# A change to a kernel

A Trainium2 kernel in raw Bass. Each change is traced through the code before it is run; then its result is given, and at the end why.

## The inputs

From the reference program:

~~~python
D_MODEL = 2048
BATCH = 1
SEQ = 256
DEPTH = 1
GRID_W = 64
N_MIXERS = 3
NORM_EPS = 1e-6
NEG_INF = -1e30
DA_HEADS = 8
DA_HEAD_DIM = 128
DA_WIDTH = DA_HEADS * 2 * DA_HEAD_DIM
DA_Q_BLOCK = 128
GLA_HEADS = 4
GLA_KEY_DIM = D_MODEL // 2
GLA_VAL_DIM = D_MODEL
GLA_DK = GLA_KEY_DIM // GLA_HEADS
GLA_DV = GLA_VAL_DIM // GLA_HEADS
GLA_GATE_RANK = 16
GLA_TAU = 16.0
GLA_CHUNK = 64
NA_HEADS = 64
NA_HEAD_DIM = 32
NA_WIDTH = NA_HEADS * NA_HEAD_DIM
NA_ROWS = 8
NA_COLS = 16
MOE_GROUPS = 4
MOE_EXPERTS_PER_GROUP = 8
MOE_EXPERTS = MOE_GROUPS * MOE_EXPERTS_PER_GROUP
MOE_TOP_K = 2
MOE_D_FF = 512
MOE_BLOCK = 128
kernel_name = "hybrid_diffattn_gla_natten_hmoe_encoder"
~~~

The reference program's inputs, by name, type and shape:

~~~text
x: float32 [1, 256, 2048]
c: float32 [1, 2048]
ada_w: float32 [1, 2048, 12288]
ada_b: float32 [1, 12288]
norm1_g: float32 [1, 2048]
norm2_g: float32 [1, 2048]
router_g_w: float32 [1, 2048, 4]
router_g_b: float32 [1, 4]
router_e_w: float32 [1, 2048, 32]
router_e_b: float32 [1, 32]
moe_w_gu: float32 [1, 32, 2048, 1024]
moe_w_d: float32 [1, 32, 512, 2048]
da_w_in: float32 [1, 2048, 6144]
da_w_out: float32 [1, 2048, 2048]
da_lam_q1: float32 [1, 128]
da_lam_k1: float32 [1, 128]
da_lam_q2: float32 [1, 128]
da_lam_k2: float32 [1, 128]
da_subln_g: float32 [1, 256]
gla_w_in: float32 [0, 2048, 6176]
gla_gate_w2_f: float32 [0, 16, 1024]
gla_gate_b_f: float32 [0, 1024]
gla_gate_w2_b: float32 [0, 16, 1024]
gla_gate_b_b: float32 [0, 1024]
gla_norm_g: float32 [0, 512]
gla_w_out: float32 [0, 2048, 2048]
na_w_in: float32 [0, 2048, 6144]
na_rpb: float32 [0, 64, 15, 31]
na_w_out: float32 [0, 2048, 2048]
final_g: float32 [2048]
~~~

## The kernel

This version passes the check below. Parts that the changes do not touch are left out, as marked.

~~~python
import math
from contextlib import ExitStack
import concourse.bass as bass
from concourse import mybir
P = 128
T = 256
TT = T // P
D = 2048
KT = D // P
HEADS, HD = 8, 128
VD = 2 * HD
EXPERTS, GROUPS, PER_GROUP = 32, 4, 8
# ... lines 13 to 23 left out
OUT_CH = 8
QKV_CH = 3 * HEADS
MOE_CH0 = QKV_CH + OUT_CH
ADA_BLK = 512
ADA_CH = 4
BIG = 1e30
class Chain:
    def __init__(self, engine, sem):
        self.engine, self.sem, self.base, self.n = engine, sem, 0, 0
# ... lines 33 to 37 left out
        self.before, self.per_turn = self.base + self.n, per_turn
        self.base, self.n = turn * per_turn + self.before, 0
    def end_loop(self, turns):
        assert self.n == self.per_turn, (self.n, self.per_turn)
        self.base, self.n = self.before + turns * self.per_turn, 0
def encoder_layer(nc, x, c, ada_w, ada_b, norm1_g, norm2_g, router_g_w, router_g_b, router_e_w, router_e_b,
# ... lines 44 to 46 left out
    ALU, ACT, AX = mybir.AluOpType, mybir.ActivationFunctionType, mybir.AxisListType
    X = AX.X
    ctx = ExitStack()
    with ctx:
        def sb(name, shape, dt=f32):
            return ctx.enter_context(nc.sbuf_tensor(name, shape, dt))
        def sem(name):
            return ctx.enter_context(nc.semaphore(name))
        ring = sb("ring", [P, RING, CH])
        ada_ring = sb("ada_ring", [P, ADA_CH, 2048])
        region_a = sb("region_a", [P, 4096])
        region_b = sb("region_b", [P, 4096])
        arena = sb("arena", [P, 6656])
        ident = sb("ident", [P, P])
        ones = sb("ones", [P, P])
        before = sb("before", [P, P])
# ... lines 63 to 71 left out
        stat = sb("stat", [P, 48])
        x_tok = region_a[:].rearrange("p (a d) -> p a d", a=TT)
        attn_t = region_a[:].rearrange("p (k t) -> p k t", k=KT)
        y_acc = x_tok
        h_t = region_b[:].rearrange("p (k t) -> p k t", k=KT)
        x_res = region_b[:].rearrange("p (a d) -> p a d", a=TT)
        x1_t = ada_ring[:, 0, 0:1024].rearrange("p (a k t) -> p a k t", a=2, k=2)
# ... lines 79 to 84 stand in the diff
        def carve(start, *shape):
            n = math.prod(shape)
            v = arena[:, start:start + n]
            if len(shape) == 2:
# ... lines 89 to 102 left out
        gate2 = carve(2048, D)
        sel = carve(4096, TT, QUAD, SLOTS)
        sel_w = carve(4352, TT, QUAD, SLOTS)
        sel_t = carve(4608, TT, P)
        hid_s = [carve(4864 + 128 * i, P) for i in range(4)]
        hid_t = carve(5376, FT, SLOTS)
# ... lines 109 to 114 stand in the diff
        chosen = rt[:, 136:200].rearrange("p (a n) -> p a n", a=TT)
        e_log, e_log2, e_hot1, e_hot2 = (rt[:, 200 + 16 * i:216 + 16 * i].rearrange("p (a n) -> p a n", a=TT)
                                         for i in range(4))
        g_hot, rt_exp_in = (rt[:, 264 + 8 * i:272 + 8 * i].rearrange("p (a n) -> p a n", a=TT) for i in range(2))
# ... lines 119 to 123 left out
        psum = ctx.enter_context(nc.psum_tensor("psum", [P, 8, 512], f32))
        B_Q, B_K, B_V, B_S, B_AT, B_O, B_MOD = 0, 1, 2, 3, 5, 6, 7
        EARLY_BANK = (B_Q, B_K, B_V, B_AT, B_O)
        B_LOGIT = 2
        B_G, B_GU, B_HT, B_D = 0, 4, 5, 6
        C_G, N1_G, N2_G, F_G, SUB_G, LAM = 0, 16, 32, 48, 64, 66
        SH1, SC1, G1, SH2, SC2, G2 = (KT * i for i in range(6))
        ssq, rstd = stat[:, 0:2], stat[:, 2:4]
        neg_max = stat[:, 4:8].rearrange("p (a b) -> p a b", a=2)
        den = stat[:, 8:12].rearrange("p (a b) -> p a b", a=2)
        rden = stat[:, 12:16].rearrange("p (a b) -> p a b", a=2)
        neg_lam = stat[:, 16:17]
        lam_tmp = stat[:, 17:21]
        osq, omid = stat[:, 21:23], stat[:, 23:25]
        ssq8 = stat[:, 26:42].rearrange("p (a b) -> p a b", a=2)
        w_loaded = [sem(f"w_loaded{i}") for i in range(RING)]
        w_used = sem("w_used")
        ada_loaded = [sem(f"ada_loaded{i}") for i in range(ADA_CH)]
        ada_used = sem("ada_used")
        vecs_loaded, x_loaded, router_loaded, x_again = map(sem, ("vecs_loaded", "x_loaded", "router_loaded",
                                                                  "x_again"))
        consts_step, consts_ready = sem("consts_step"), sem("consts_ready")
        dist_ready = sem("dist_ready")
        dve_step, act_step = sem("dve_step"), sem("act_step")
        vecs_transposed, cols_ready = sem("vecs_transposed"), sem("cols_ready")
        silu_exp, silu_ready = sem("silu_exp"), sem("silu_ready")
        lam_prod, lam_summed, lam_exp = sem("lam_prod"), sem("lam_summed"), sem("lam_exp")
        x_squared, x_mean, x_root, x_scaled = map(sem, ("x_squared", "x_mean", "x_root", "x_scaled"))
        x_transposed, x_copied = sem("x_transposed"), sem("x_copied")
        mod_summed, mod_ready = sem("mod_summed"), sem("mod_ready")
        h_ready = sem("h_ready")
        qkv_ready = sem("qkv_ready")
        s_done, s_read, max_ready, e_done, a_ready = map(sem, ("s_done", "s_read", "max_ready", "e_done", "a_ready"))
        at_done, at_copied, o_done, o_squared, o_mean, o_root, o_rstd, o_normed, ot_done, ot_copied = map(
            sem, ("at_done", "at_copied", "o_done", "o_squared", "o_mean", "o_root", "o_rstd", "o_normed",
                  "ot_done", "ot_copied"))
# ... lines 160 to 176 stand in the diff
        def w_gu(e):
            return moe_w_gu[0, bass.ds(e, 1), :, :].rearrange("e (k p) n -> p (e k) n", p=P)
        def w_d(e):
# ... lines 180 to 182 left out
        def moe_slot(j):
            return (MOE_CH0 + j) % RING
        def moe_loads(m, j):
            return m + (MOE_CH0 + j) // RING + 1
        block = ctx.enter_context(nc.Block())
        @block.sync
        def _(sp):
# ... lines 190 to 202 left out
            def load_head(h, par):
                for j in range(3):
                    if not isinstance(h, int):
                        sp.wait_ge(w_used, h * 3 + (j - RING + 1))
                    sp.dma_start(slot16(3 * par + j), w_in[:, :, bass.ds(h * VD + D * j, VD)])\
                        .then_inc(w_loaded[3 * par + j], 16)
# ... lines 209 to 244 left out
        def _(gp):
# ... lines 246 to 248 left out
            nc.gpsimd.affine_select(out=ident[:], in_=ident[:], compare_op=ALU.not_equal, fill=1.0, base=0,
                                    pattern=[[-1, P]], channel_multiplier=1).then_inc(consts_ready, 1)
            step.link(nc.gpsimd.memset(before[:], 0.0))
            nc.gpsimd.affine_select(out=before[:], in_=before[:], compare_op=ALU.is_ge, fill=1.0, base=0,
                                    pattern=[[-1, P]], channel_multiplier=1).then_inc(consts_ready, 1)
            nc.gpsimd.iota(slot_no[:], pattern=[[1, SLOTS]], base=1, channel_multiplier=0,
                           allow_small_or_imprecise_dtypes=True).then_inc(consts_ready, 1)
            nc.gpsimd.iota(neg_dist, pattern=[[P, TT], [-1, T]], base=0, channel_multiplier=1,
                           allow_small_or_imprecise_dtypes=True).then_inc(dist_ready, 1)
            def load_ada(b, cols):
                for j in range(ADA_CH):
                    if not (isinstance(b, int) and b == 0):
                        gp.wait_ge(ada_used, b * ADA_CH + (j - ADA_CH + 1))
                    gp.dma_start(ada_ring[:, j, :].rearrange("p (k n) -> p k n", k=4),
                                 w_ada[:, 4 * j:4 * j + 4, bass.ds(cols, ADA_BLK)]).then_inc(ada_loaded[j], 16)
            load_ada(0, 0)
            load_ada(1, D)
            with gp.Fori(1, 4) as m:
                load_ada(m * 2, m * ADA_BLK)
                load_ada(m * 2 + 1, m * ADA_BLK + D)
            with gp.Fori(8, 24) as b:
                load_ada(b, b * ADA_BLK)
            gp.wait_ge(ada_used, 24 * ADA_CH)
            gp.wait_ge(mod_ready, 12)
            nc.gpsimd.tensor_tensor(diag, ident[:].unsqueeze(1).to_broadcast([P, KT, P]),
                                    mod[:, G1:G1 + KT].unsqueeze(2).to_broadcast([P, KT, P]), ALU.mult)\
                .then_inc(diag_ready, 1)
            gp.wait_ge(w_used, QKV_CH)
            gp.dma_start(x_res, x[0].rearrange("(a p) d -> p a d", p=P)).then_inc(x_again, 16)
            gp.wait_ge(gate_spread, 4)
            gp.wait_ge(mod_ready, 24)
# ... lines 280 to 287 stand in the diff
                .then_inc(diag_ready, 1)
        @block.tensor
        def _(pe):
            mm = nc.tensor.matmul
            pe.wait_ge(vecs_loaded, 160)
            pe.wait_ge(consts_ready, 4)
            nc.tensor.transpose(psum[:, B_MOD, 0:70], raw_vecs[0:70, :], ident[0:70, 0:70])\
                .then_inc(vecs_transposed, 1)
            nc.tensor.transpose(psum[:, B_MOD, 128:224], raw_adab[0:96, :], ident[0:96, 0:96])\
                .then_inc(vecs_transposed, 1)
            pe.wait_ge(lam_prod, 1)
            mm(psum[:, B_O, 0:2], ones[:], lam_tmp[:, 0:2], start=True, stop=True).then_inc(lam_summed, 1)
            def sum_mod(b, par):
                pe.wait_ge(ada_used, b * ADA_CH + ADA_CH)
                if isinstance(b, int) and b == 0:
                    pe.wait_ge(cols_ready, 2)
                else:
                    pe.wait_ge(mod_ready, b)
                for j in range(4):
                    last = mm(psum[:, B_MOD, 4 * par + j:4 * par + j + 1], acc[:, par, P * j:P * (j + 1)],
                              ones[:, 0:1], start=True, stop=True)
                last.then_inc(mod_summed, 1)
            sum_mod(0, 0)
            for r in range(8):
# ... lines 312 to 315 left out
                for k in (2 * r, 2 * r + 1):
                    for a in range(TT):
                        at = (k % 2) * T + a * P
                        last = nc.tensor.transpose(psum[:, r % 4, at:at + P], x_tok[:, a, P * k:P * (k + 1)], ident[:])
                last.then_inc(x_transposed, 1)
            sum_mod(1, 1)
            def scores(h, par):
                pe.wait_ge(qkv_ready, h * 3 + 2)
                for a in range(TT):
                    if not (isinstance(h, int) and h == 0):
                        pe.wait_ge(s_read, h * 2 + (a - 1))
                    for i in range(2):
                        last = mm(psum[:, B_S + a, T * i:T * (i + 1)], q_t[:, par, i, P * a:P * (a + 1)],
                                  k_t[:, par, i, :], start=True, stop=True)
                    last.then_inc(s_done, 1)
            def transpose_probs(h):
# ... lines 332 to 335 left out
                for a in range(TT):
                    pe.wait_ge(a_ready, h * 2 + (a + 1))
                    for kk in range(TT):
                        at = (TT * a + kk) * P
                        last = nc.tensor.transpose(psum[:, B_AT, at:at + P], prob[:, a, 0, P * kk:P * (kk + 1)],
                                                   ident[:])
                last.then_inc(at_done, 1)
            def attend(h, par):
# ... lines 344 to 348 left out
                for a in range(TT):
                    for kk in range(TT):
                        last = mm(psum[:, B_O, VD * a:VD * (a + 1)], prob_t[:, a, kk, :], v_tok[:, par, kk, :],
                                  start=kk == 0, stop=kk == TT - 1)
                last.then_inc(o_done, 1)
            def transpose_out(h):
                for a in range(TT):
                    pe.wait_ge(o_normed, h * 2 + (a + 1))
                    for half in range(2):
                        at = half * T + a * P
                        last = nc.tensor.transpose(psum[:, B_AT, at:at + P], o_norm[:, a, P * half:P * (half + 1)],
                                                   ident[:])
                last.then_inc(ot_done, 1)
            def qk_product(h, par, j):
                s = 3 * par + j
                pe.wait_ge(w_loaded[s], w_turn(h, par))
                pe.wait_ge(qkv_ready, h * 3 + (j - 2))
                for i in range(2):
                    for k in range(KT):
                        last = mm(psum[:, B_Q + j, T * i:T * (i + 1)], slot16(s)[:, k, P * i:P * (i + 1)],
                                  h_t[:, k, :], start=k == 0, stop=k == KT - 1)
                last.then_inc(w_used, 1)
            def v_product(h, par):
                s = 3 * par + 2
                pe.wait_ge(w_loaded[s], w_turn(h, par))
                pe.wait_ge(qkv_ready, h * 3)
                for a in range(TT):
                    for k in range(KT):
                        last = mm(psum[:, B_V, VD * a:VD * (a + 1)], h_t[:, k, P * a:P * (a + 1)],
                                  slot16(s)[:, k, :], start=k == 0, stop=k == KT - 1)
# ... lines 379 to 393 stand in the diff
                    pe.wait_ge(w_loaded[n], 16)
                for a in range(2):
                    for k in range(4 * m, 4 * m + 4):
                        w, h = slot16(n), h_t[:, k, :]
                        lhs, rhs = (h[:, P * a:P * (a + 1)], w[:, k, :]) if n == 2 else (w[:, k, P * a:P * (a + 1)], h)
                        last = mm(psum[:, EARLY_BANK[n], T * a:T * (a + 1)], lhs, rhs, start=k == 0 and a == 0,
                                  stop=k == KT - 1, skip_group_check=True)
                if m == 3:
                    last.then_inc(w_used, 1)
            for m in range(3):
                pe.wait_ge(h_ready, m + 1)
                for n in range(5):
                    quarter(n, m)
                    if n == 1:
                        sum_mod(2 * m + 2, 0)
                sum_mod(2 * m + 3, 1)
            pe.wait_ge(h_ready, 4)
            for n in range(4):
                quarter(n, 3)
            scores(0, 0)
# ... lines 414 to 438 stand in the diff
                pe.wait_ge(x1_ready, ch + 1)
                if ch >= 2:
                    pe.wait_ge(x1_copied, ch - 1)
                for k in range(2):
                    for a in range(TT):
                        at = k * T + a * P
                        cols = VD * ch + P * k
                        last = nc.tensor.transpose(psum[:, ch % 2, at:at + P], x_res[:, a, cols:cols + P], ident[:])
                last.then_inc(x1_transposed, 1)
            def add_logits(ch):
                pe.wait_ge(x1_copied, ch + 1)
                if ch == 0:
                    pe.wait_ge(router_scaled, 1)
                for a in range(TT):
                    for k in range(2):
                        last = mm(psum[:, B_LOGIT, 36 * a:36 * (a + 1)], x1_t[:, ch % 2, k, P * a:P * (a + 1)],
                                  router_wa[:, 2 * ch + k, :], start=ch == 0 and a == 0 and k == 0,
                                  stop=ch == OUT_CH - 1 and k == 1, skip_group_check=True)
                last.then_inc(logits_added, 1)
            for ch in range(OUT_CH):
# ... lines 459 to 462 left out
                for a in range(TT):
                    for k in range(KT):
                        last = mm(psum[:, 3 + ch % 4, VD * a:VD * (a + 1)], attn_t[:, k, P * a:P * (a + 1)],
                                  slot16(n % RING)[:, k, :], start=k == 0, stop=k == KT - 1)
                last.then_inc(w_used, 1)
                if ch == 0:
# ... lines 469 to 476 stand in the diff
                    for k in range(KT):
                        last = mm(psum[:, B_MOD, 0:36], mod[:, SH2 + k:SH2 + k + 1].to_broadcast([P, P]),
                                  router_w[:, k, :], start=k == 0, stop=k == KT - 1)
                    last.then_inc(bias_spread, 1)
# ... lines 481 to 487 left out
            pe.wait_ge(assigned, 1)
            mm(psum[:, B_HT, 0:32], before[:], chosen[:, 0, :], start=True, stop=True)
            mm(psum[:, B_HT, 32:64], before[:], chosen[:, 1, :], start=True, stop=False)
# ... lines 491 to 496 stand in the diff
                    pe.wait_ge(ht_copied, g * QUAD)
                for a in range(TT):
# ... lines 499 to 518 stand in the diff
                        if j == 0 and not (first and i == 0):
                            pe.wait_ge(hid_ready, m)
                        for kk in range(4):
                            k = 4 * j + kk
                            for n in range(4):
                                last = mm(psum[32 * n:32 * n + 32, B_GU, 0:256].rearrange("p (a b) -> p a b", a=2),
                                          x_items[:, k, SLOTS * i:SLOTS * (i + 1)], w[:, kk, :, n, :],
                                          start=k == 0, stop=k == KT - 1)
                        if j < 3:
                            last.then_inc(w_used, 1)
                    last.then_inc(w_used, 1)
                    pe.wait_ge(hid_ready, m + 1)
                    if i == 0:
                        pe.wait_ge(selt_copied, g + 1)
                    nc.tensor.transpose(psum[:, B_HT, 0:P], hid_s[3], ident[:]).then_inc(ht_done, 1)
                    pe.wait_ge(ht_copied, m + 1)
                    if not (first and i < 2):
                        pe.wait_ge(o_act, m * 2 - 2)
                        pe.wait_ge(o_dve, m * 2 - 2)
                    for j in (4, 5):
# ... lines 539 to 541 left out
                        for kk in range(2):
                            k = 2 * (j - 4) + kk
                            for n in range(4):
                                last = mm(psum[32 * n:32 * n + 32, B_D + i % 2, :], hid_t[:, k, :], w[:, kk, n, :],
                                          start=k == 0, stop=k == FT - 1)
                        last.then_inc(w_used, 1)
                pe.wait_ge(o_act, g * 2 * QUAD + 2 * QUAD)
                pe.wait_ge(o_dve, g * 2 * QUAD + 2 * QUAD)
# ... lines 550 to 556 stand in the diff
            with pe.Fori(1, MAIN) as g:
                moe_group(g)
            pe.wait_ge(tables_ready, 1)
            extra_groups = pe.value_load(extra_i[0:1, EXTRA:EXTRA + 1], min_val=0, max_val=EXTRA // QUAD)
            with pe.Fori(0, EXTRA // QUAD) as g:
# ... lines 562 to 572 stand in the diff
            act.wait_ge(cols_ready, 1)
            A(silu_c[:], vcols[:, C_G:C_G + KT], ACT.Exp, scale=-1.0).then_inc(silu_exp, 1)
            act.wait_ge(lam_summed, 1)
            A(lam_tmp[:, 2:4], psum[:, B_O, 0:2], ACT.Exp).then_inc(lam_exp, 1)
            act.wait_ge(x_loaded, 16)
            for a in range(TT):
                A(region_b[:, D * a:D * (a + 1)], x_tok[:, a, :], ACT.Square,
                  accum_out=ssq[:, a:a + 1]).then_inc(x_squared, 1)
            act.wait_ge(x_mean, 1)
            A(rstd, rstd, ACT.Sqrt).then_inc(x_root, 1)
            for r in range(8):
                act.wait_ge(x_transposed, r + 1)
                A(region_b[:, 512 * r:512 * (r + 1)], psum[:, r % 4, :], ACT.Copy).then_inc(x_copied, 1)
            def exps(h):
                for a in range(TT):
                    act.wait_ge(max_ready, h * 2 + (a + 1))
                    for i in range(2):
                        A(prob[:, a, i, :], prob[:, a, i, :], ACT.Exp, bias=neg_max[:, a, i:i + 1],
                          accum_out=den[:, a, i:i + 1]).then_inc(e_done, 1)
            def copy_qkv(h, par, j):
                dst = (q_t, k_t, v_tok)[j][:, par, :, :].rearrange("p a b -> p (a b)")
                act.wait_ge(w_used, h * 3 + (j + 1))
                early = isinstance(h, int) and h == 1 and j < 2
                A(dst, psum[:, EARLY_BANK[3 + j] if early else B_Q + j, :], ACT.Copy, scale=HD ** -0.5 if j == 0 else 1.0).then_inc(qkv_ready, 1)
            def copy_probs(h):
                act.wait_ge(at_done, h + 1)
                A(prob_t.rearrange("p a b c -> p (a b c)"), psum[:, B_AT, :], ACT.Copy).then_inc(at_copied, 1)
            def norm_out(h):
                act.wait_ge(o_done, h + 1)
                for a in range(TT):
                    A(o_norm[:, a, :], psum[:, B_O, VD * a:VD * (a + 1)], ACT.Square,
                      accum_out=osq[:, a:a + 1]).then_inc(o_squared, 1)
                act.wait_ge(o_mean, h + 1)
                A(omid, omid, ACT.Sqrt).then_inc(o_root, 1)
                act.wait_ge(o_rstd, h + 1)
                for a in range(TT):
                    A(o_norm[:, a, :], psum[:, B_O, VD * a:VD * (a + 1)], ACT.Copy,
                      scale=omid[:, a:a + 1]).then_inc(o_normed, 1)
            def copy_out(h):
                act.wait_ge(ot_done, h + 1)
                for half in range(2):
                    A(attn_t[:, bass.ds(h * 2 + half, 1), :].rearrange("p a b -> p (a b)"),
                      psum[:, B_AT, T * half:T * (half + 1)], ACT.Copy,
                      scale=vcols[:, SUB_G + half:SUB_G + half + 1]).then_inc(ot_copied, 1)
            def head(h, par):
                exps(h - 1)
                copy_qkv(h, par, 0)
                copy_probs(h - 1)
                copy_qkv(h, par, 1)
                norm_out(h - 1)
                copy_qkv(h, par, 2)
                copy_out(h - 1)
# ... lines 625 to 632 left out
            norm_out(0)
            copy_out(0)
            with act.Fori(1, HEADS // 2) as pair:
# ... lines 636 to 647 stand in the diff
                    if ch + a:
                        act.wait_ge(x1_squared, TT * ch + a)
                    A(junk, x_res[:, a, VD * ch:VD * (ch + 1)], ACT.Square,
                      accum_out=ssq8[:, a, ch:ch + 1]).then_inc(x1_squared, 1)
                if ch == 0:
                    for n, b in enumerate((0, 1, B_LOGIT, B_MOD)):
                        act.wait_ge(gate_spread, 5 + n)
                        A(gate2[:, 512 * n:512 * (n + 1)], psum[:, b, :], ACT.Copy).then_inc(gate_ready, 1)
                act.wait_ge(x1_transposed, ch + 1)
                if ch >= 2:
                    act.wait_ge(logits_added, ch - 1)
                A(x1_t[:, ch % 2, :, :].rearrange("p k t -> p (k t)"), psum[:, ch % 2, :], ACT.Copy)\
                    .then_inc(x1_copied, 1)
            act.wait_ge(x1_mean, 1)
            A(rstd, rstd, ACT.Sqrt).then_inc(x1_root, 1)
            act.wait_ge(shifted, 1)
# ... lines 664 to 669 stand in the diff
                for i in range(QUAD):
                    m = g * QUAD + i
                    act.wait_ge(w_used, m * RING + (MOE_CH0 + 4))
                    A(hid_s[0], psum[:, B_GU, 0:P], ACT.Exp, scale=-1.0).then_inc(gate_exp, 1)
                    act.wait_ge(ht_done, m + 1)
                    A(hid_t.rearrange("p a b -> p (a b)"), psum[:, B_HT, 0:P], ACT.Copy).then_inc(ht_copied, 1)
                    act.wait_ge(w_used, m * RING + (MOE_CH0 + 6))
                    for n in (0, 1):
                        A(o_items[32 * i:32 * i + 32, 512 * n:512 * (n + 1)],
                          psum[32 * n:32 * n + 32, B_D + i % 2, :], ACT.Copy).then_inc(o_act, 1)
            with act.Fori(0, MAIN) as g:
                moe_group(g)
            act.wait_ge(tables_ready, 1)
            extra_groups = act.value_load(extra_i[0:1, EXTRA:EXTRA + 1], min_val=0, max_val=EXTRA // QUAD)
            with act.Fori(0, EXTRA // QUAD) as g:
# ... lines 685 to 698 stand in the diff
            v.tensor_copy(adab[:], psum[:, B_MOD, 128:224]).then_inc(cols_ready, 1)
            dve.wait_ge(cols_ready, 1)
            v.tensor_tensor(lam_tmp[:, 0:2], vcols[:, LAM:LAM + 2], vcols[:, LAM + 2:LAM + 4], ALU.mult)\
# ... lines 702 to 708 left out
            dve.wait_ge(dist_ready, 1)
# ... lines 710 to 714 left out
            def ada_chunk(b, par, j):
                dve.wait_ge(ada_loaded[j], b * 16 + 16)
                if j == 0 and not (isinstance(b, int) and b < 2):
                    dve.wait_ge(mod_summed, b - 1)
                for kk in range(4):
                    k = 4 * j + kk
                    w = ada_ring[:, j, ADA_BLK * kk:ADA_BLK * (kk + 1)]
                    if k == 0:
                        ins = v.tensor_scalar(acc[:, par, :], w, silu_c[:, k:k + 1], None, ALU.mult)
                    else:
                        ins = v.scalar_tensor_tensor(out=acc[:, par, :], in0=w, scalar=silu_c[:, k:k + 1],
                                                     in1=acc[:, par, :], op0=ALU.mult, op1=ALU.add)
                    if kk < 3:
                        step.link(ins)
                ins.then_inc(ada_used, 1)
                dve.wait_ge(ada_used, b * ADA_CH + (j + 1))
            def keep_mod(b, par, col):
                dve.wait_ge(mod_summed, b + 1)
                v.tensor_tensor(mod[:, bass.ds(col, 4)], psum[:, B_MOD, 4 * par:4 * par + 4],
                                adab[:, bass.ds(col, 4)], ALU.add).then_inc(mod_ready, 1)
            def early_col(b):
                return (b % 2) * SC1 + (b // 2) * 4
            def make_h(m):
# ... lines 738 to 741 left out
                for k in range(4 * m, 4 * m + 4):
                    last = v.tensor_scalar(h_t[:, k, :], h_t[:, k, :], a1[:, k:k + 1], mod[:, SH1 + k:SH1 + k + 1],
# ... lines 744 to 762 left out
            keep_mod(7, 1, early_col(7))
            make_h(3)
            def add_bias(h):
                step.link(v.tensor_scalar(neg_dist, neg_dist, 0.5, None, ALU.mult))
                for a in range(TT):
                    dve.wait_ge(s_done, h * 2 + (a + 1))
                    if a == 0 and not (isinstance(h, int) and h == 0):
                        dve.wait_ge(at_done, h)
                    v.tensor_tensor(prob[:, a, :, :], psum[:, B_S + a, :].rearrange("p (i k) -> p i k", i=2),
                                    neg_dist[:, a:a + 1, :].to_broadcast([P, 2, T]), ALU.add).then_inc(s_read, 1)
                    dve.wait_ge(s_read, h * 2 + (a + 1))
                    v.reduce_max(neg_max[:, a, :], prob[:, a, :, :], X, negate=True).then_inc(max_ready, 1)
            def combine(h):
                for a in range(TT):
                    dve.wait_ge(e_done, h * 4 + (2 * a + 2))
                    step.link(v.reciprocal(rden[:, a, :], den[:, a, :]))
                    step.link(v.tensor_tensor(rden[:, a, 1:2], rden[:, a, 1:2], neg_lam, ALU.mult))
                    step.link(v.tensor_scalar(prob[:, a, 0, :], prob[:, a, 0, :], rden[:, a, 0:1], None, ALU.mult))
                    v.scalar_tensor_tensor(out=prob[:, a, 0, :], in0=prob[:, a, 1, :], scalar=rden[:, a, 1:2],
                                           in1=prob[:, a, 0, :], op0=ALU.mult, op1=ALU.add).then_inc(a_ready, 1)
            def out_rstd(h):
                dve.wait_ge(o_squared, h * 2 + 2)
# ... lines 785 to 802 stand in the diff
            ada_chunk(9, 1, 0)
            ada_chunk(9, 1, 1)
            add_bias(0)
            ada_chunk(9, 1, 2)
# ... lines 807 to 828 stand in the diff
            out_rstd(HEADS - 1)
            dve.wait_ge(router_loaded, 64)
            v.tensor_tensor(router_wa, router_w[:], a2[:].unsqueeze(2).to_broadcast([P, KT, 36]), ALU.mult)\
                .then_inc(router_scaled, 1)
            dve.wait_ge(gate_ready, 4)
            dve.wait_ge(x_again, 16)
            for ch in range(OUT_CH):
                cols = slice(VD * ch, VD * (ch + 1))
                dve.wait_ge(w_used, QKV_CH + ch + 1)
                if ch:
                    dve.wait_ge(x1_ready, ch)
                v.tensor_tensor(y_tmp, psum[:, 3 + ch % 4, :].rearrange("p (a n) -> p a n", a=TT),
                                gate1[:, cols].unsqueeze(1).to_broadcast([P, TT, VD]), ALU.mult).then_inc(y_read, 1)
                dve.wait_ge(y_read, ch + 1)
                v.tensor_tensor(x_res[:, :, cols], x_res[:, :, cols], y_tmp, ALU.add).then_inc(x1_ready, 1)
                if ch == 2:
                    dve.wait_ge(bias_spread, 1)
                    step.link(v.tensor_tensor(router_b[:], router_b[:], psum[:, B_MOD, 0:36], ALU.add))
            dve.wait_ge(x1_squared, OUT_CH * TT)
            step.link(v.reduce_sum(ssq, ssq8, X))
            v.tensor_scalar(rstd, ssq, 1.0 / D, EPS, ALU.mult, ALU.add).then_inc(x1_mean, 1)
            dve.wait_ge(x1_root, 1)
            step.link(v.reciprocal(rstd, rstd))
            dve.wait_ge(logits_added, OUT_CH)
# ... lines 853 to 904 left out
            n_over, counts, first, upto = rt_n
# ... lines 906 to 944 left out
            def moe_group(g, first_group=False):
# ... lines 946 to 955 left out
                for a in range(TT):
                    ins = v.tensor_scalar(sel[:, a, :, :], sel[:, a, :, :], rstd[:, a:a + 1], None, ALU.mult)
# ... lines 958 to 960 left out
                for q in range(4):
                    ks = slice(4 * q, 4 * q + 4)
                    dve.wait_ge(gathered, g * 4 + (q + 1))
                    step.link(v.tensor_tensor(x_items[:, ks, :],
                                              psum[:, B_G + q, :].rearrange("p (k s) -> p k s", k=4),
                                              a2[:, ks].unsqueeze(2).to_broadcast([P, 4, P]), ALU.mult))
                    v.tensor_tensor(x_items[:, ks, :], x_items[:, ks, :],
                                    mod[:, SH2 + 4 * q:SH2 + 4 * q + 4].unsqueeze(2).to_broadcast([P, 4, P]), ALU.add)\
                        .then_inc(items_ready, 1)
                for i in range(QUAD):
                    m = g * QUAD + i
                    dve.wait_ge(gate_exp, m + 1)
                    step.link(v.tensor_scalar_add(hid_s[1], hid_s[0], 1.0))
                    step.link(v.reciprocal(hid_s[2], hid_s[1]))
                    step.link(v.tensor_tensor(hid_s[1], hid_s[2], psum[:, B_GU, 0:P], ALU.mult))
                    v.tensor_tensor(hid_s[3], hid_s[1], psum[:, B_GU, P:2 * P], ALU.mult).then_inc(hid_ready, 1)
                    dve.wait_ge(w_used, m * RING + (MOE_CH0 + 6))
                    for n in (2, 3):
                        v.tensor_copy(o_items[32 * i:32 * i + 32, 512 * n:512 * (n + 1)],
                                      psum[32 * n:32 * n + 32, B_D + i % 2, :]).then_inc(o_dve, 1)
# ... lines 981 to 992 stand in the diff
            moe_group(0, first_group=True)
            per_group = 2 * TT + 1 + 4 + 3 * QUAD
            with dve.Fori(1, MAIN) as g:
                step.start_loop(g - 1, per_group)
                moe_group(g)
            step.end_loop(MAIN - 1)
            extra_groups = dve.value_load(extra_i[0:1, EXTRA:EXTRA + 1], min_val=0, max_val=EXTRA // QUAD)
            with dve.Fori(0, EXTRA // QUAD) as g:
                with dve.If(g < extra_groups):
                    step.start_loop(g, per_group)
# ... lines 1003 to 1024 stand in the diff
def kernel(**inputs):
    import numpy as _np
    import concourse.bacc as _bacc
    from concourse import mybir as _mybir
# ... lines 1029 to 1039 left out
~~~

## The check

Each version is built for the chip and then run in the instruction-level simulator with its race detector on. The run must end, and the outputs must be finite and agree with the reference within bounds. A version can fail by a data race, a semaphore race, a deadlock, NaN or inf, wrong values, a read of memory that it has not written, or a refusal by the build. The simulator fills memory that was never written with NaN and refuses most reads of bytes that still belong to an earlier tile. The race detector takes semaphore waits and drains, with what follows from them, as order. Queue order serves between TensorE's matmuls and transposes, except in the row-tile case below; on another engine it does not order a compute instruction's write after an earlier compute instruction's read, whatever the distance. It also counts as data races, when nothing orders them, two engines on one PSUM bank and 32-partition quadrant, reads included; two matmuls from different row tiles of one tiling mode into one bank and quadrant; and two Pool instructions in which different Q7 cores both read or both write the same 16 partitions, the cores being counted from each operand's start partition. A wait on an engine's compute instruction covers its earlier compute instructions. Most reads of SBUF or PSUM bytes last written under another tensor's name are refused, padding included.

## Change 1, to the kernel above

~~~diff
--- before.py
+++ after.py
@@ -79,6 +79,7 @@
         router_wa = ada_ring[:, 0, 1024:1600].rearrange("p (k n) -> p k n", k=KT)
         over = [ada_ring[:, 1, 512 * i:512 * (i + 1)].rearrange("p (a b) -> p a b", a=EXTRA) for i in range(3)]
         junk = ada_ring[:, 1, 1536:1792]
+        final_gain = ada_ring[:, 0, :]
         x_items = ada_ring[:, 2, :].rearrange("p (k s) -> p k s", k=KT)
         diag = ada_ring[:, 3, :].rearrange("p (k s) -> p k s", k=KT)
         gate1 = ada_ring[:, 2, :]
@@ -109,6 +110,7 @@
         y_tmp = carve(5504, TT, T)
         rank1 = carve(6016, TT, ITEMS)
         weight = carve(6112, TT, ITEMS)
+        y_part = [ada_ring[:, 1, 512 * i:512 * (i + 1)] for i in range(2)]
         rt = carve(6208, 448)
         logits = rt[:, 0:72].rearrange("p (a n) -> p a n", a=TT)
         by_group = rt[:, 72:136].rearrange("p (a n) -> p a n", a=TT * GROUPS)
@@ -160,17 +162,17 @@
         diag_ready, gate_spread, gate_ready = sem("diag_ready"), sem("gate_spread"), sem("gate_ready")
         y_read, x1_ready, x1_squared = sem("y_read"), sem("x1_ready"), sem("x1_squared")
         x1_mean, x1_root = sem("x1_mean"), sem("x1_root")
-        x1_transposed, x1_copied, logits_added, router_scaled, bias_spread, y_zeroed = map(
-            sem, ("x1_transposed", "x1_copied", "logits_added", "router_scaled", "bias_spread", "y_zeroed"))
+        x1_transposed, x1_copied, logits_added, router_scaled, bias_spread, y_started = map(
+            sem, ("x1_transposed", "x1_copied", "logits_added", "router_scaled", "bias_spread", "y_started"))
         shifted, route_exp, assigned, ranked, tables_ready = map(
             sem, ("shifted", "route_exp", "assigned", "ranked", "tables_ready"))
         sel_ready, selt_done, selt_copied, gathered, items_ready = map(
             sem, ("sel_ready", "selt_done", "selt_copied", "gathered", "items_ready"))
-        gu_done, gate_exp, hid_ready, ht_done, ht_copied, d_done, o_dve, o_act, y_done, y_added = map(
-            sem, ("gu_done", "gate_exp", "hid_ready", "ht_done", "ht_copied", "d_done", "o_dve", "o_act",
-                  "y_done", "y_added"))
-        x2_ready, x2_squared, x2_mean, x2_root, fin_spread, out_ready, stored, fin_step = map(
-            sem, ("x2_ready", "x2_squared", "x2_mean", "x2_root", "fin_spread", "out_ready", "stored", "fin_step"))
+        gu_done, gate_exp, hid_ready, ht_done, ht_copied, o_dve, o_act, y_done, y_taken, y_added = map(
+            sem, ("gu_done", "gate_exp", "hid_ready", "ht_done", "ht_copied", "o_dve", "o_act",
+                  "y_done", "y_taken", "y_added"))
+        x2_ready, x2_squared, x2_mean, x2_root, out_ready, stored, fin_step = map(
+            sem, ("x2_ready", "x2_squared", "x2_mean", "x2_root", "out_ready", "stored", "fin_step"))
         w_in = da_w_in[0].rearrange("(k p) n -> p k n", p=P)
         w_out = da_w_out[0].rearrange("(k p) n -> p k n", p=P)
         w_ada = ada_w[0].rearrange("(k p) n -> p k n", p=P)
@@ -280,8 +282,6 @@
             nc.gpsimd.tensor_tensor(diag, ident[:].unsqueeze(1).to_broadcast([P, KT, P]),
                                     mod[:, G2:G2 + KT].unsqueeze(2).to_broadcast([P, KT, P]), ALU.mult)\
                 .then_inc(diag_ready, 1)
-            gp.wait_ge(w_used, MOE_CH0)
-            nc.gpsimd.memset(region_a[:], 0.0).then_inc(y_zeroed, 1)
             gp.wait_ge(gate_spread, 8)
             nc.gpsimd.tensor_tensor(diag, ident[:].unsqueeze(1).to_broadcast([P, KT, P]),
                                     vcols[:, F_G:F_G + KT].unsqueeze(2).to_broadcast([P, KT, P]), ALU.mult)\
@@ -379,15 +379,17 @@
                 last.then_inc(w_used, 1)
             def w_turn(h, par):
                 return 16 if isinstance(h, int) else (h - par) * 8 + 16
-            def head(h, par):
+            def head(h, par, b, third=False):
                 scores(h - 1, 1 - par)
                 qk_product(h, par, 0)
-                sum_mod(h * 2 + 7, 1)
+                sum_mod(*b(0))
                 transpose_probs(h - 1)
                 qk_product(h, par, 1)
-                sum_mod(h * 2 + 8, 0)
+                sum_mod(*b(1))
                 attend(h - 1, 1 - par)
                 v_product(h, par)
+                if third:
+                    sum_mod(*b(2))
                 transpose_out(h - 1)
             def quarter(n, m):
                 if m == 0:
@@ -414,25 +416,28 @@
             quarter(4, 3)
             sum_mod(8, 0)
             v_product(1, 1)
-            sum_mod(9, 1)
             transpose_probs(0)
             attend(0, 0)
             transpose_out(0)
-            sum_mod(10, 0)
-            with pe.Fori(1, HEADS // 2) as pair:
-                head(pair * 2, 0)
-                head(pair * 2 + 1, 1)
+            with pe.Fori(1, 3) as pair:
+                head(pair * 2, 0, lambda i: (pair * 4 + (5 + i), (1 + i) % 2))
+                head(pair * 2 + 1, 1, lambda i: (pair * 4 + (7 + i), (1 + i) % 2))
+            head(6, 0, lambda i: (17 + i, (17 + i) % 2), third=True)
+            head(7, 1, lambda i: (20 + i, (20 + i) % 2), third=True)
             last_head = HEADS - 1
             scores(last_head, 1)
             sum_mod(23, 1)
             pe.wait_ge(diag_ready, 1)
             pe.wait_ge(qkv_ready, QKV_CH)
-            pe.wait_ge(mod_ready, 24)
-            for n, b in enumerate((B_Q, B_K, B_V, B_MOD)):
+            def spread_diag(n, b):
                 mm(psum[:, b, :], ones[:], diag[:, 4 * n:4 * n + 4, :].rearrange("p a b -> p (a b)"),
                    start=True, stop=True).then_inc(gate_spread, 1)
+            for n, b in enumerate((B_Q, B_K, B_V)):
+                spread_diag(n, b)
             transpose_probs(last_head)
             attend(last_head, 1)
+            pe.wait_ge(mod_ready, 24)
+            spread_diag(3, B_MOD)
             transpose_out(last_head)
             pe.wait_ge(ot_copied, 2 * HEADS)
             def transpose_x1(ch):
@@ -469,8 +474,7 @@
                     pe.wait_ge(gate_ready, 4)
                     pe.wait_ge(diag_ready, 2)
                     for i, b in enumerate((0, 1, B_LOGIT, B_MOD)):
-                        mm(psum[:, b, :], ones[:], diag[:, 4 * i:4 * i + 4, :].rearrange("p a b -> p (a b)"),
-                           start=True, stop=True).then_inc(gate_spread, 1)
+                        spread_diag(i, b)
                 if ch == 1:
                     pe.wait_ge(gate_ready, 8)
                     pe.wait_ge(router_loaded, 64)
@@ -491,6 +495,9 @@
             mm(psum[:, B_HT, 32:64], ones[:], chosen[:, 0, :], start=False, stop=True)
             mm(psum[:, B_HT, 64:96], ones[:], chosen[:, 0, :], start=True, stop=False)
             mm(psum[:, B_HT, 64:96], ones[:], chosen[:, 1, :], start=False, stop=True).then_inc(ranked, 1)
+            pe.wait_ge(diag_ready, 3)
+            for n in range(4):
+                spread_diag(n, B_G + n)
             def moe_group(g, first=False):
                 pe.wait_ge(sel_ready, g + 1)
                 if not first:
@@ -499,20 +506,25 @@
                     last = nc.tensor.transpose(psum[:, B_HT, P * a:P * (a + 1)],
                                                sel_w[:, a, :, :].rearrange("p a b -> p (a b)"), ident[:])
                 last.then_inc(selt_done, 1)
-                if not first:
-                    pe.wait_ge(y_added, g * 8)
-                for q in range(4):
+                if first:
+                    pe.wait_ge(gate_ready, 12)
+                else:
+                    pe.wait_ge(y_taken, g * 8)
+                def gather(q):
                     for kk in range(4):
                         for a in range(TT):
                             k = 4 * q + kk
                             last = mm(psum[:, B_G + q, P * kk:P * (kk + 1)], x_res[:, a, P * k:P * (k + 1)],
                                       sel[:, a, :, :].rearrange("p a b -> p (a b)"), start=a == 0, stop=a == TT - 1)
                     last.then_inc(gathered, 1)
+                gather(0)
                 for i in range(QUAD):
                     m = g * QUAD + i
                     for j in range(4):
                         s = moe_slot(j)
                         w = ring[:, s, :].rearrange("p (k two n f) -> p k two n f", k=4, two=2, n=4)
+                        if i == 0 and j < 3:
+                            gather(j + 1)
                         pe.wait_ge(w_loaded[s], moe_loads(m, j) * 16)
                         if i == 0:
                             pe.wait_ge(items_ready, g * 4 + (j + 1))
@@ -550,7 +562,7 @@
                 for a in range(TT):
                     for n in range(4):
                         if a:
-                            pe.wait_ge(y_added, g * 8 + (n + 1))
+                            pe.wait_ge(y_taken, g * 8 + (n + 1))
                         mm(psum[:, B_G + n, :], sel_t[:, a, :], o_items[:, 512 * n:512 * (n + 1)],
                            start=True, stop=True).then_inc(y_done, 1)
             moe_group(0, first=True)
@@ -562,11 +574,6 @@
                 with pe.If(g < extra_groups):
                     moe_group(g + MAIN)
                 pe.end_ifs()
-            pe.wait_ge(diag_ready, 3)
-            for n in range(4):
-                last = mm(psum[:, B_GU + n, :], ones[:], diag[:, 4 * n:4 * n + 4, :].rearrange("p a b -> p (a b)"),
-                          start=True, stop=True)
-            last.then_inc(fin_spread, 1)
         @block.scalar
         def _(act):
             A = nc.scalar.activation
@@ -636,12 +643,15 @@
                 head(pair * 2, 0)
                 head(pair * 2 + 1, 1)
             exps(HEADS - 1)
-            for n, b in enumerate((B_Q, B_K, B_V, B_MOD)):
+            def keep_gate1(n, b):
                 act.wait_ge(gate_spread, n + 1)
                 A(gate1[:, 512 * n:512 * (n + 1)], psum[:, b, :], ACT.Copy).then_inc(gate_ready, 1)
+            for n, b in enumerate((B_Q, B_K, B_V)):
+                keep_gate1(n, b)
             copy_probs(HEADS - 1)
             norm_out(HEADS - 1)
             copy_out(HEADS - 1)
+            keep_gate1(3, B_MOD)
             for ch in range(OUT_CH):
                 act.wait_ge(x1_ready, ch + 1)
                 for a in range(TT):
@@ -664,6 +674,10 @@
             A(rt_exp_in, rt_exp_in, ACT.Exp).then_inc(route_exp, 1)
             act.wait_ge(shifted, 2)
             A(rt_gap, rt_gap, ACT.Exp).then_inc(route_exp, 1)
+            for n in range(4):
+                act.wait_ge(gate_spread, 9 + n)
+                A(final_gain[:, 512 * n:512 * (n + 1)], psum[:, B_G + n, :], ACT.Copy).then_inc(gate_ready, 1)
+            A(region_a[:], region_b[:], ACT.Copy).then_inc(y_started, 1)
             def moe_group(g):
                 act.wait_ge(selt_done, g + 1)
                 A(sel_t.rearrange("p a b -> p (a b)"), psum[:, B_HT, 0:T], ACT.Copy).then_inc(selt_copied, 1)
@@ -685,14 +699,16 @@
                 with act.If(g < extra_groups):
                     moe_group(g + MAIN)
                 act.end_ifs()
+            A(stat[:, 44:45], stat[:, 43:44], ACT.Sqrt).then_inc(act_step, 1)
+            act.wait_ge(x2_ready, 1)
+            A(x_res[:, 0, :], y_acc[:, 0, :], ACT.Square, accum_out=ssq[:, 0:1]).then_inc(x2_squared, 1)
             for a in range(TT):
-                act.wait_ge(x2_ready, a + 1)
-                A(y_acc[:, a, :], x_res[:, a, :], ACT.Square, accum_out=ssq[:, a:a + 1]).then_inc(x2_squared, 1)
                 act.wait_ge(x2_mean, a + 1)
                 A(rstd[:, a:a + 1], rstd[:, a:a + 1], ACT.Sqrt).then_inc(x2_root, 1)
         @block.vector
         def _(dve):
             v = nc.vector
+            v.memset(stat[:, 42:45], 1.0).then_inc(consts_ready, 1)
             step = Chain(dve, dve_step)
             dve.wait_ge(vecs_transposed, 2)
             v.tensor_copy(vcols[:], psum[:, B_MOD, 0:70]).then_inc(cols_ready, 1)
@@ -785,18 +801,22 @@
                 v.tensor_scalar(omid, osq, 1.0 / VD, EPS, ALU.mult, ALU.add).then_inc(o_mean, 1)
                 dve.wait_ge(o_root, h + 1)
                 v.reciprocal(omid, omid).then_inc(o_rstd, 1)
-            def head(h):
-                b = h * 2 + 8
+            def head(h, b, par, third=False, late=False):
                 add_bias(h - 1)
-                ada_chunk(b, 0, 0)
-                ada_chunk(b, 0, 1)
+                if late:
+                    keep_mod(b - 2, par, b * 4 - 8)
+                ada_chunk(b, par, 0)
+                ada_chunk(b, par, 1)
                 combine(h - 1)
-                ada_chunk(b, 0, 2)
-                ada_chunk(b, 0, 3)
-                keep_mod(b - 1, 1, b * 4 - 4)
+                ada_chunk(b, par, 2)
+                ada_chunk(b, par, 3)
+                keep_mod(b - 1, 1 - par, b * 4 - 4)
                 for j in range(ADA_CH):
-                    ada_chunk(b + 1, 1, j)
-                keep_mod(b, 0, b * 4)
+                    ada_chunk(b + 1, 1 - par, j)
+                keep_mod(b, par, b * 4)
+                if third:
+                    for j in range(ADA_CH):
+                        ada_chunk(b + 2, par, j)
                 out_rstd(h - 1)
             for j in range(ADA_CH):
                 ada_chunk(8, 0, j)
@@ -807,22 +827,19 @@
             combine(0)
             ada_chunk(9, 1, 3)
             keep_mod(8, 0, 32)
-            for j in range(ADA_CH):
-                ada_chunk(10, 0, j)
             out_rstd(0)
-            keep_mod(9, 1, 36)
-            for j in range(ADA_CH):
-                ada_chunk(11, 1, j)
-            keep_mod(10, 0, 40)
             per_head = 8 * 3 + 1 + 3 * TT
-            with dve.Fori(1, HEADS // 2) as pair:
+            with dve.Fori(1, 3) as pair:
                 step.start_loop(pair - 1, 2 * per_head)
-                head(pair * 2)
-                head(pair * 2 + 1)
-            step.end_loop(HEADS // 2 - 1)
+                head(pair * 2, pair * 4 + 6, 0)
+                head(pair * 2 + 1, pair * 4 + 8, 0)
+            step.end_loop(2)
+            head(6, 18, 0, third=True)
+            head(7, 21, 1, third=True, late=True)
             add_bias(HEADS - 1)
+            keep_mod(22, 0, 88)
+            combine(HEADS - 1)
             keep_mod(23, 1, 92)
-            combine(HEADS - 1)
             dve.wait_ge(mod_ready, 24)
             step.link(v.scalar_tensor_tensor(out=a2[:], in0=mod[:, SC2:SC2 + KT], scalar=1.0,
                                              in1=vcols[:, N2_G:N2_G + KT], op0=ALU.add, op1=ALU.mult))
@@ -981,12 +998,18 @@
                     if first_group and i == 2:
                         plan_further_items()
                 if first_group:
-                    dve.wait_ge(y_zeroed, 1)
+                    dve.wait_ge(y_started, 1)
                 for a in range(TT):
                     for n in range(4):
-                        dve.wait_ge(y_done, g * 8 + (4 * a + n + 1))
+                        at = 4 * a + n
                         cols = slice(512 * n, 512 * (n + 1))
-                        v.tensor_tensor(y_acc[:, a, cols], y_acc[:, a, cols], psum[:, B_G + n, :], ALU.add)\
+                        dve.wait_ge(y_done, g * 8 + (at + 1))
+                        if at >= 2:
+                            dve.wait_ge(y_added, g * 8 + (at - 1))
+                        v.tensor_tensor(y_part[at % 2], psum[:, B_G + n, :], gate2[:, cols], ALU.mult)\
+                            .then_inc(y_taken, 1)
+                        dve.wait_ge(y_taken, g * 8 + (at + 1))
+                        v.tensor_tensor(y_acc[:, a, cols], y_acc[:, a, cols], y_part[at % 2], ALU.add)\
                             .then_inc(y_added, 1)
                 dve.wait_ge(y_added, g * 8 + 8)
                 v.memset(stat[:, 42:43], 0.0)
@@ -1003,22 +1026,23 @@
                     moe_group(g + MAIN)
                 dve.end_ifs()
             step.end_loop(0)
+            v.memset(stat[:, 42:43], 0.0).then_inc(x2_ready, 1)
+            v.tensor_tensor(x_res[:, 1, :], y_acc[:, 1, :], y_acc[:, 1, :], ALU.mult).then_inc(fin_step, 1)
+            dve.wait_ge(fin_step, 1)
+            v.reduce_sum(ssq[:, 1:2], x_res[:, 1, :], X).then_inc(fin_step, 1)
             for a in range(TT):
-                v.tensor_tensor(y_acc[:, a, :], y_acc[:, a, :], gate2, ALU.mult).then_inc(fin_step, 1)
-                dve.wait_ge(fin_step, 3 * a + 1)
-                v.tensor_tensor(x_res[:, a, :], x_res[:, a, :], y_acc[:, a, :], ALU.add).then_inc(x2_ready, 1)
-                dve.wait_ge(x2_squared, a + 1)
+                if a == 0:
+                    dve.wait_ge(x2_squared, 1)
+                else:
+                    dve.wait_ge(fin_step, 2)
                 v.tensor_scalar(rstd[:, a:a + 1], ssq[:, a:a + 1], 1.0 / D, EPS, ALU.mult, ALU.add)\
                     .then_inc(x2_mean, 1)
+            for a in range(TT):
                 dve.wait_ge(x2_root, a + 1)
                 v.reciprocal(rstd[:, a:a + 1], rstd[:, a:a + 1]).then_inc(fin_step, 1)
-                dve.wait_ge(fin_step, 3 * a + 2)
-                v.tensor_scalar(x_res[:, a, :], x_res[:, a, :], rstd[:, a:a + 1], None, ALU.mult).then_inc(fin_step, 1)
-                dve.wait_ge(fin_step, 3 * a + 3)
-                dve.wait_ge(fin_spread, 1)
-                v.tensor_tensor(x_res[:, a, :], x_res[:, a, :],
-                                psum[:, B_GU:B_GU + 4, :].rearrange("p a b -> p (a b)"), ALU.mult)\
-                    .then_inc(out_ready, 1)
+                dve.wait_ge(fin_step, a + 3)
+                v.scalar_tensor_tensor(out=x_res[:, a, :], in0=y_acc[:, a, :], scalar=rstd[:, a:a + 1],
+                                       in1=final_gain, op0=ALU.mult, op1=ALU.mult).then_inc(out_ready, 1)
 _INS = ['x', 'c', 'ada_w', 'ada_b', 'norm1_g', 'norm2_g', 'router_g_w', 'router_g_b', 'router_e_w', 'router_e_b',
         'moe_w_gu', 'moe_w_d', 'da_w_in', 'da_w_out', 'da_lam_q1', 'da_lam_k1', 'da_lam_q2', 'da_lam_k2',
         'da_subln_g', 'final_g']
~~~

### Trace

1. The hunks, in order.
- `final_gain` = `ada_ring[:,0,:]`, shared with `x1_t` and `router_wa`.
- `y_part` = `ada_ring[:,1,0:1024]`, shared with `over`.
- Semaphores: `y_zeroed` becomes `y_started`; `d_done` and `fin_spread` go; `y_taken` comes.
- Pool: the memset of `region_a` and its wait go.
- PE `head`: takes `b` and `third`. Its loop becomes `Fori(1, 3)`, followed by plain calls `head(6, ...)` and `head(7, ...)`.
- PE: `spread_diag` on banks 0, 1, 2, then 7 later; a third spread to banks 0-3 after `ranked`; gathers interleaved; `y_taken` replaces `y_added`; the final spread goes.
- ACT: `keep_gate1` split; `final_gain` copies; `region_a` copied from `region_b`; new tail.
- DVE: `v.memset(stat[:, 42:45], 1.0).then_inc(consts_ready, 1)` as its first instruction; `head` re-indexed; new accumulation; new tail.

2. Modulation indices. PE pair 1 runs `sum_mod` 9, 10, 11, 12; pair 2 runs 13 to 16; head 6 runs 17, 18, 19; head 7 runs 20, 21, 22; then 23. Parities are b % 2 throughout. DVE pair 1 does chunks 10 to 13 and keeps 9 to 12; pair 2 does chunks 14 to 17 and keeps 13 to 16; head 6 does chunks 18, 19, 20 and keeps 17, 18; head 7 keeps 19, 20, 21 and does chunks 21, 22, 23; the tail keeps 22 and 23. Each block appears once.

3. Can the late blocks deadlock? `sum_mod(20)` waits `mod_ready` 20, which is keep 19. In DVE `head(7, 21, 1, late)` that is `keep_mod(19, 1, 76)`, right after `add_bias(6)`, whose scores PE issued earlier. `sum_mod(23)` waits `mod_ready` 23, keep 22, which follows `add_bias(7)`; `scores(7)` precedes it on PE. `ada_chunk(23)` waits `mod_summed` 22, that is `sum_mod(21)`. No cycle. The chain count is 62 links per turn (8 * 3 + 1 + 6 per head, two heads), which is `2 * per_head`, and `end_loop(2)` has two turns.

4. Does the plain integer head 6 wait for its weights? `qk_product` has `pe.wait_ge(w_loaded[s], w_turn(h, par))`, and `w_turn` has `return 16 if isinstance(h, int) else (h - par) * 8 + 16`. In the old loop head 6 gave 6 * 8 + 16 = 64. Now `head(6, 0, ...)` passes an int, so the wait is 16. Slot 0 is loaded for heads 0, 2, 4 and 6, reaching 16, 32, 48 and 64. The greatest wait PE has made on it before is 48, in pair 2.

5. Does anything else order that load before the read? SP starts it after `w_used` 13 and reports only to `w_loaded[0]`. The other PE waits there, such as those on `qkv_ready`, `s_read`, `ada_used` and `mod_ready`, do not follow from this load. The DMA write into `slot16(0)` and the matmul reads of head 6 are unordered, a data race. The Trainium skill's DMA page says only the full increment shows that data has landed. Head 7 has the same fault.

6. The new DVE memset increments `consts_ready`. Who else does? Pool does it visibly for `ident`, `before` and `slot_no`; lines 246-248, which come before these, are left out. PE waits `pe.wait_ge(consts_ready, 4)`, unchanged. The old kernel passed, so at least one more increment exists; with `ones` also a constant that PE needs, four in all fits the 4.

7. What can meet 4 now? With four old increments there are five. The memset is DVE's first instruction and has no wait in front of it. The Trainium skill's architecture page states that the engines run independently and meet only through semaphores, so this increment is unordered with Pool's and with PE's wait. Value 4 can come from Pool's four, or from Pool's first three plus DVE's one. In the latter case PE passes while Pool's fourth, the `slot_no` iota, may be unfinished. The wait no longer names one set of increments: a semaphore race. It stands at the second wait of the PE stream, long before head 6.

8. Is the memset itself harmless to data? `stat[:, 43:44]` is read by ACT's late Sqrt warm-up and is written under `stat`; the ordering of many intervening waits covers it. Only the counter it uses is at fault.

9. Third spread: PE waits `assigned` and `diag_ready` 3. Banks 0 and 1 were emptied by ACT (`x1_copied` 8 was awaited in `add_logits(7)`); banks 2 and 3 were last read by DVE before `assigned`. `moe_group(0)` waits `gate_ready` 12 before gathering into them. ACT's `final_gain` write waits `gate_spread` 9 and up, later on PE than every `add_logits`, so old reads of `x1_t` and `router_wa` are covered.

10. `region_a` copy: PE reads of `attn_t` end before `gate_spread` 12, and DVE's additions to `x_res` precede `x1_ready` 8, which ACT awaited. DVE waits `y_started` before its first addition to `y_acc`. This closes.

11. `y_part`: alternates by `at % 2`; before reuse `y_added` reaches at - 1, the addition two back. Before group 0 uses it, the i = 3 `step.link` waits follow `plan_further_items`, so earlier DVE use of `over` is covered; whether extra groups reread `over` is in lines left out. The `y_taken` waits release each bank before the a = 1 matmul, and `g * 8` before the next gather.

12. Tail: `x2_ready` comes from a DVE memset after the `y_added` waits; ACT squares row 0 into `x_res[:, 0, :]`, and DVE writes `x_res[:, 1, :]`. The last `scalar_tensor_tensor` waits `fin_step` 3, then 4, and has two SBUF tensor inputs at partition 0. `x2_root` covers row 0's ACT write. It closes.

13. Two faults stand. The shared `consts_ready` is met at the start of the PE stream, since DVE's increment is unordered with a wait of 4 among five increments. The head 6 weight wait of 16 instead of 64 is a certain data race too, but comes after several heads. The count of four old increments rests partly on lines left out; should the total be such that the wait is still unambiguous, the data race would decide. The forecast is a semaphore race first.

Verdict before the run: it fails with a semaphore race (chance of passing: 3 in 100).

### Result

The version failed with a semaphore race.

~~~text
SemaphoreRace: PE (I-659) waits for semaphore $117 consts_ready >= 4, which can be met by Pool (I-506) (incremented it to 1), DVE (I-3944) (incremented it to 2), Pool (I-509) (incremented it to 3), Pool (I-514) (incremented it to 4) and also by Pool (I-506) (incremented it to 1), Pool (I-509) (incremented it to 3), Pool (I-514) (incremented it to 4), Pool (I-517) (incremented it to 5): on hardware the wait may pass after either.
~~~

## Trying a fix

Step 7 found it: DVE I-3944 is the new memset, and PE I-659 can meet consts_ready >= 4 with it while Pool I-517, the fourth Pool increment, is pending. Steps 4 and 5 found w_turn's 16 for heads 6 and 7, hidden behind it; both are mended.

~~~diff
--- before.py
+++ after.py
@@ -379,5 +379,5 @@
                 last.then_inc(w_used, 1)
             def w_turn(h, par):
-                return 16 if isinstance(h, int) else (h - par) * 8 + 16
+                return (h - par) * 8 + 16
             def head(h, par, b, third=False):
                 scores(h - 1, 1 - par)
@@ -709,5 +709,5 @@
         def _(dve):
             v = nc.vector
-            v.memset(stat[:, 42:45], 1.0).then_inc(consts_ready, 1)
+            v.memset(stat[:, 42:45], 1.0)
             step = Chain(dve, dve_step)
             dve.wait_ge(vecs_transposed, 2)
~~~

With Pool alone on consts_ready, the wait for 4 counts one set. ACT's first wait on cols_ready comes from a later DVE instruction, so the bare memset stays ordered before the Sqrt. Heads 0 and 1 still wait for 16; heads 6 and 7 now wait for 64. Left-out rereads of over, which y_part overlays, and the tail's unwaited second write of stat column 42 remain risks. Chance of passing: 76 in 100.

The patched version failed with a data race.

~~~text
RaceCondition: Single-core race (core 0)
WRITE(stat) without proper synchronization with prior op WRITE(stat) which is DVE instruction #1108, but this WRITE is only synchronized with DVE instructions through #1107.
Prior Instruction I-5789 : DVE Memset wait:S[y_added]>=R[DVE_tmp_5781] out=[dt.float32@stat_set+42:[[48, 128], [1, 1]]] mode=Const constant=0 
Current Instruction I-6037 : DVE Memset out=[dt.float32@stat_set+42:[[48, 128], [1, 1]]] mode=Const constant=0  update:S[x2_ready]++1
~~~

### A second try, on top of the first

The first fault is gone: the run passed consts_ready and the head 6 weights and now shows a fault they hid. DVE's I-5789 is moe_group's closing memset of stat column 42, which waits on y_added but increments nothing. I-6037, the tail memset with x2_ready, writes the same column. The detector calls the earlier one DVE instruction 1108, and only those through 1107 are synchronized with the tail. Between groups, later waits cover that memset, but after the last one no wait on a later DVE instruction follows. The added tail line set it off. x2_ready needs only an instruction behind the y_added waits, so its target can change. A column of neg_max is dead after exps(HEADS - 1), whose e_done combine(HEADS - 1) waits for, and many DVE waits follow.

~~~diff
--- before.py
+++ after.py
@@ -1027,5 +1027,5 @@
                 dve.end_ifs()
             step.end_loop(0)
-            v.memset(stat[:, 42:43], 0.0).then_inc(x2_ready, 1)
+            v.memset(neg_max[:, 0, 0:1], 0.0).then_inc(x2_ready, 1)
             v.tensor_tensor(x_res[:, 1, :], y_acc[:, 1, :], y_acc[:, 1, :], ALU.mult).then_inc(fin_step, 1)
             dve.wait_ge(fin_step, 1)
~~~

The tail memset no longer overlaps I-5789. It writes stat column 4, whose printed write and read both lie before the MoE part and are covered by its waits. x2_ready still comes once, after all y_added waits, before ACT squares row 0. No count changes. A left-out late use of neg_max is unlikely; the remaining risk is a further hidden fault in the new tail. Chance of passing: 86 in 100.

The patched version passed the check.

The run confirms the patched version in the simulator; it was not run on a chip. The patch cures the faults. The last hunk mattered only to the check: both memsets of column 42 write 0.0, so either order leaves the same bytes. The patch gives up only the memset's own increment, and the early `x2_ready` signal stays. That `neg_max` has no later use rests partly on left-out lines. For the tail, ACT could wait for `fin_step` 1 instead, but its square would then follow DVE's multiply. No run tested the `w_turn` hunk alone.

## Why change 1 failed

The deciding rule is in the first message: a wait that different sets of increments can meet is a semaphore race. The Trainium skill's overview says engines run in parallel and synchronize only through semaphores, so nothing fixes when the DVE increment comes. In the passing kernel only Pool's four increments fed the wait.

Chip harm is unclear. No printed PE instruction reads `slot_no`, so PE could pass one constant early without visible damage; the later reader of `slot_no` is in lines left out.

The second run showed another fault. The race detector takes waits and drains as order, and does not take DVE's queue order between two writes of the same bytes. Before the change the tail had no memset of column 42, and each group's memset but the last was followed by the next group's waits.

The trace in hindsight. The forecast was right, and steps 6 and 7 reached the real cause of the first failure: the fifth increment on a counter awaited at 4. Step 6 inferred four older increments partly from lines left out; the message confirms four, all on Pool, and with them the doubt in step 13 is settled. The unfinished one is the `slot_no` iota, since Pool's printed code has no later increment of `consts_ready`.

Steps 4 and 5 named a second fault: integer head 6 waits 16 where 6 * 8 + 16 = 64 is needed. The patched version does not have it, since `w_turn` now returns `(h - par) * 8 + 16`; that race by itself was not run.

Step 12 missed a third. It looked at what the tail memset signals and found that the tail closes, but did not look at what the memset writes: column 42, just written by the last group's memset. The second run refused that pair of writes, so step 13's count of two faults was one short.

Step 11 left extra groups' use of `over` open. The patched version passed with `y_part` unchanged, so the check found no fault there.

To carry over. When a change adds an increment to an existing semaphore, count every increment and every threshold on it, and ask whether the new one can stand in for one the waiter needs. It cannot if it is ordered after the wait, or after the increments that the wait counts. When a loop body is peeled into plain integer calls, recompute each branch that tests `isinstance(h, int)`. When an instruction is added only to carry a signal, check the bytes it writes as well: after an earlier read or write of them on the same Vector queue, the check still needs a wait or an explicit drain in between.
